# Schedule tightening: group-norm and fill slots, a later retention wait before the merge, the kept post-norm bank moved to the vector engine, and earlier first weight splits

A Trainium2 kernel in raw Bass, reviewed for correctness before it was run.

## The reference

~~~python
import jax, jax.numpy as jnp
from jax import lax
import numpy as np
D_MODEL = 1024
BATCH = 1
SEQ = 512
DEPTH = 1
CHUNK = 64
Q_BLOCK = 128
SB_HEADS = 8
SB_HEAD_DIM = 64
SB_WIDTH = SB_HEADS * SB_HEAD_DIM
RET_HEADS = 4
RET_KEY_DIM = 128
RET_VALUE_DIM = 128
RET_QK_WIDTH = RET_HEADS * RET_KEY_DIM
RET_V_WIDTH = RET_HEADS * RET_VALUE_DIM
D_FF = 4 * D_MODEL
RMS_EPS = 1e-6
GN_EPS = 1e-5
ROPE_BASE = 10000.0
SPLIT_SIZES = (SB_WIDTH, SB_WIDTH, SB_WIDTH,
               RET_QK_WIDTH, RET_QK_WIDTH, RET_V_WIDTH, RET_V_WIDTH,
               D_MODEL, D_MODEL)
SPLIT_POINTS = tuple(int(p) for p in np.cumsum(SPLIT_SIZES)[:-1])
W_IN_COLS = int(sum(SPLIT_SIZES))
kernel_name = "sandwich_macaron_stickbreak_retention_hybrid"
def rms_norm(x, g):
    xf = x.astype(jnp.float32)
    y = xf * lax.rsqrt(jnp.mean(xf * xf, axis=-1, keepdims=True) + RMS_EPS)
    return (y * g.astype(jnp.float32)).astype(x.dtype)
def swiglu(h, w_gate, w_up, w_down):
    return (jax.nn.silu(h @ w_gate) * (h @ w_up)) @ w_down
def rotary(x, pos):
    half = x.shape[-1] // 2
    inv_freq = ROPE_BASE ** (-jnp.arange(half, dtype=jnp.float32) / half)
    ang = pos[:, None] * inv_freq[None, :]
    cos = jnp.cos(ang)[None, :, None, :]
    sin = jnp.sin(ang)[None, :, None, :]
    x1, x2 = x[..., :half], x[..., half:]
    return jnp.concatenate([x1 * cos - x2 * sin, x1 * sin + x2 * cos], axis=-1)
def stick_breaking_attention(q, k, v):
    seq = q.shape[1]
    scale = q.shape[-1] ** -0.5
    outs = []
    for i in range(seq // Q_BLOCK):
        start, end = i * Q_BLOCK, (i + 1) * Q_BLOCK
        qb = q[:, start:end]
        kb = k[:, :end]
        vb = v[:, :end]
        z = jnp.einsum('bqhd,bkhd->bhqk', qb, kb) * scale
        t_pos = start + jnp.arange(Q_BLOCK)
        s_pos = jnp.arange(end)
        causal = s_pos[None, :] < t_pos[:, None]
        log_keep = jnp.where(causal, jax.nn.log_sigmoid(-z), 0.0)
        suffix = lax.cumsum(log_keep, axis=3, reverse=True)
        between = jnp.concatenate(
            [suffix[..., 1:], jnp.zeros_like(suffix[..., :1])], axis=-1)
        w = jnp.where(causal, jnp.exp(jax.nn.log_sigmoid(z) + between), 0.0)
        outs.append(jnp.einsum('bhqk,bkhd->bqhd', w, vb))
    return jnp.concatenate(outs, axis=1)
def retention_chunkwise(q, k, v, log_gamma):
    b, seq, h, dk = q.shape
    dv = v.shape[-1]
    n = seq // CHUNK
    qc = q.reshape(b, n, CHUNK, h, dk)
    kc = k.reshape(b, n, CHUNK, h, dk)
    vc = v.reshape(b, n, CHUNK, h, dv)
    idx = jnp.arange(CHUNK, dtype=jnp.float32)
    diff = idx[:, None] - idx[None, :]
    inner_decay = jnp.where(diff[None] >= 0,
                            jnp.exp(jnp.maximum(diff, 0.0)[None] * log_gamma[:, None, None]),
                            0.0)
    scores = jnp.einsum('bnchd,bnmhd->bnhcm', qc, kc) * inner_decay
    inner = jnp.einsum('bnhcm,bnmhe->bnche', scores, vc)
    k_decay = jnp.exp((CHUNK - 1 - idx)[:, None] * log_gamma[None, :])
    chunk_kv = jnp.einsum('bnmhd,bnmhe->nbhde', kc * k_decay[None, None, :, :, None], vc)
    chunk_decay = jnp.exp(CHUNK * log_gamma)[None, :, None, None]
    def step(state, kv):
        return chunk_decay * state + kv, state
    _, prev_states = lax.scan(step, jnp.zeros((b, h, dk, dv), jnp.float32), chunk_kv)
    q_decay = jnp.exp((idx + 1.0)[:, None] * log_gamma[None, :])
    cross = jnp.einsum('bnchd,nbhde->bnche', qc * q_decay[None, None, :, :, None], prev_states)
    return (inner + cross).reshape(b, seq, h, dv)
def head_group_norm(o):
    mu = jnp.mean(o, axis=-1, keepdims=True)
    var = jnp.mean(jnp.square(o - mu), axis=-1, keepdims=True)
    return (o - mu) * lax.rsqrt(var + GN_EPS)
def setup_inputs(seed: int = 0) -> dict:
    key = jax.random.key(seed)
    ks = jax.random.split(key, 20)
    def dense(k, fan_in, fan_out):
        return jax.random.normal(k, (DEPTH, fan_in, fan_out), jnp.float32) * fan_in ** -0.5
    def gain(k):
        return 1.0 + 0.02 * jax.random.normal(k, (DEPTH, D_MODEL), jnp.float32)
    return {
        "x": jax.random.normal(ks[0], (BATCH, SEQ, D_MODEL), jnp.float32),
        "g_ffn1_pre": gain(ks[1]),
        "g_ffn1_post": gain(ks[2]),
        "w_ffn1_gate": dense(ks[3], D_MODEL, D_FF),
        "w_ffn1_up": dense(ks[4], D_MODEL, D_FF),
        "w_ffn1_down": dense(ks[5], D_FF, D_MODEL),
        "g_mix_pre": gain(ks[6]),
        "w_in": dense(ks[7], D_MODEL, W_IN_COLS),
        "w_proj_sb": dense(ks[8], SB_WIDTH, D_MODEL),
        "w_proj_ret": dense(ks[9], RET_V_WIDTH, D_MODEL),
        "w_out": dense(ks[10], D_MODEL, D_MODEL),
        "g_mix_post": gain(ks[11]),
        "g_ffn2_pre": gain(ks[12]),
        "g_ffn2_post": gain(ks[13]),
        "w_ffn2_gate": dense(ks[14], D_MODEL, D_FF),
        "w_ffn2_up": dense(ks[15], D_MODEL, D_FF),
        "w_ffn2_down": dense(ks[16], D_FF, D_MODEL),
    }
def reference(x, g_ffn1_pre, g_ffn1_post, w_ffn1_gate, w_ffn1_up, w_ffn1_down,
              g_mix_pre, w_in, w_proj_sb, w_proj_ret, w_out, g_mix_post,
              g_ffn2_pre, g_ffn2_post, w_ffn2_gate, w_ffn2_up, w_ffn2_down):
    b, seq, _ = x.shape
    f32 = jnp.float32
    pos = jnp.arange(seq, dtype=f32)
    log_gamma = jnp.log(1.0 - 2.0 ** (-5.0 - jnp.arange(RET_HEADS, dtype=f32)))
    for l in range(DEPTH):
        h = rms_norm(x, g_ffn1_pre[l])
        x = x + 0.5 * rms_norm(swiglu(h, w_ffn1_gate[l], w_ffn1_up[l], w_ffn1_down[l]),
                               g_ffn1_post[l])
        h = rms_norm(x, g_mix_pre[l])
        proj = h @ w_in[l]
        (q_sb, k_sb, v_sb, q_r, k_r, v_r, g_r,
         gate_sb, gate_ret) = jnp.split(proj, SPLIT_POINTS, axis=-1)
        shp_sb = (b, seq, SB_HEADS, SB_HEAD_DIM)
        o_sb = stick_breaking_attention(q_sb.reshape(shp_sb).astype(f32),
                                        k_sb.reshape(shp_sb).astype(f32),
                                        v_sb.reshape(shp_sb).astype(f32))
        o_sb = o_sb.reshape(b, seq, SB_WIDTH).astype(x.dtype)
        shp_qk = (b, seq, RET_HEADS, RET_KEY_DIM)
        qr = rotary(q_r.reshape(shp_qk).astype(f32), pos)
        kr = rotary(k_r.reshape(shp_qk).astype(f32), pos) * RET_KEY_DIM ** -0.5
        vr = v_r.reshape(b, seq, RET_HEADS, RET_VALUE_DIM).astype(f32)
        o_r = head_group_norm(retention_chunkwise(qr, kr, vr, log_gamma))
        o_r = (o_r.reshape(b, seq, RET_V_WIDTH) * jax.nn.silu(g_r.astype(f32))).astype(x.dtype)
        merged = (jax.nn.sigmoid(gate_sb) * (o_sb @ w_proj_sb[l])
                  + jax.nn.sigmoid(gate_ret) * (o_r @ w_proj_ret[l]))
        x = x + rms_norm(merged @ w_out[l], g_mix_post[l])
        h = rms_norm(x, g_ffn2_pre[l])
        x = x + 0.5 * rms_norm(swiglu(h, w_ffn2_gate[l], w_ffn2_up[l], w_ffn2_down[l]),
                               g_ffn2_post[l])
    return x
_drawn_inputs = setup_inputs
def setup_inputs(seed=0):
    import zlib
    import numpy as np
    out = dict(_drawn_inputs(seed))
    spreads = {}
    factors = {'g_ffn1_pre': 2.904,
     'g_ffn1_post': 4.391,
     'g_mix_post': 11.022,
     'g_ffn2_pre': 19.849,
     'g_ffn2_post': 33.831}
    for name, (base, spread) in spreads.items():
        noise = np.random.default_rng([zlib.crc32(name.encode()), seed]).standard_normal(out[name].shape)
        drawn = base * np.exp(spread * noise) if base else spread * noise
        out[name] = __import__('jax').numpy.asarray(drawn.astype(out[name].dtype))
    for name, factor in factors.items():
        out[name] = (out[name] * factor).astype(out[name].dtype)
    return out
~~~

## The kernel before

This version passed the check below.

Parts that the change does not touch are left out, as marked.

~~~python
from contextlib import ExitStack
import numpy as np
import concourse.bass as bass
from concourse import mybir
ALU = mybir.AluOpType
ACT = mybir.ActivationFunctionType
F32 = mybir.dt.float32
F32R = mybir.dt.float32r
P = 128
T = 512
D = 1024
KD = D // P
TT = T // P
FF = 4096
NF = FF // P
SBH, SBD = 8, 64
RH, RD = 4, 128
PAIRS = SBH * SBD // P
RMS_EPS, GN_EPS = 1e-6, 1e-5
ARENA = 212832
UNIT = KD * P
SLOTS = 4
AHEAD = 2
U_UP1 = 0
U_DOWN1 = U_UP1 + 2 * NF
U_V = U_DOWN1 + NF
U_HEADS = U_V + 8
U_MERGE = U_HEADS + 5 * PAIRS
U_OUT = U_MERGE + 4 * KD
U_UP2 = U_OUT + KD
U_DOWN2 = U_UP2 + 2 * NF
U_END = U_DOWN2 + NF
C_QSB, C_KSB, C_VSB, C_QR, C_KR, C_VR, C_GR, C_GATE_SB, C_GATE_RET = 0, 4, 8, 12, 16, 20, 24, 28, 36
IDENT, ONES, MEAN, NEG_TRI, NEG_ONES, EPS = 0, 128, 256, 384, 512, 640
CONST_COLS = 642
def constants():
# ... lines 37 to 43 left out
    c[:, EPS] = RMS_EPS
    c[:, EPS + 1] = GN_EPS
    log_gamma = np.log(1.0 - 2.0 ** (-5.0 - np.arange(RH)))
    lag = np.arange(T)[None, :] - p[:, None]
    decay = np.where(lag[:, None] >= 0, np.exp(np.maximum(lag, 0)[:, None] * log_gamma[None, :, None]), 0.0)
    decay = (decay * RD ** -0.5).astype(np.float32)
    half = RD // 2
    inv = (np.float32(10000.0) ** (-np.arange(half, dtype=np.float32) / np.float32(half))).astype(np.float32)
    ang = (np.arange(T, dtype=np.float32)[None, :] * inv[:, None]).astype(np.float32)
    cos, sin = np.cos(ang.astype(np.float64)), np.sin(ang.astype(np.float64))
    rope = np.stack([np.concatenate([cos, cos]), np.concatenate([sin, -sin])], 1).astype(np.float32)
    return c, decay, rope
FILLS = [("q", 0), ("k", 0)]
for _p in range(PAIRS):
    FILLS += [("qr", _p), ("kr", _p)] + ([("q", _p + 1), ("k", _p + 1)] if _p + 1 < PAIRS else []) + [("g", _p)]
FILL_COL = {"q": C_QSB, "k": C_KSB, "qr": C_QR, "kr": C_KR, "g": C_GR}
def schedule_heads():
    tiles = [(p, hh, b) for p in range(PAIRS) for hh in range(3) for b in reversed(range(TT))]
    fill = [("mm", f, k) for f in range(len(FILLS)) for k in range(KD)]
    fill += [("gate", j, k) for j in range(2) for k in range(KD)]
    per_pair = 12
    gn_at = {4: "a", 5: "b", 6: "c", 8: "d", 9: "e", 11: "f"}
    groups = []
    for n in range(len(tiles) + 12):
        group = []
        if n < len(tiles):
            group.append(("z", tiles[n]))
        if 2 <= n < len(tiles) + 2 and tiles[n - 2][1] < 2:
            group.append(("s", tiles[n - 2]))
        if 4 <= n < len(tiles) + 4:
            group.append(("o", tiles[n - 4]))
        p, r = n // per_pair, n % per_pair
        if r == 11 and p < PAIRS:
            group.append(("sb_out", p))
        if p >= 1 and r in gn_at:
            group.append(("gn_" + gn_at[r], p - 1))
        groups.append(group)
    lead, last = 2 * KD, per_pair * PAIRS - 6
    need = (len(FILLS) - 1) * KD
    events, at = fill[:lead], lead
    for n, group in enumerate(groups):
        events += group
        upto = lead + (need - lead) * (n + 1) // last if n < last else (
            need + (len(fill) - need) * (n + 1 - last) // (len(groups) - last))
        events += fill[at:upto]
        at = upto
    return events
def build(nc, x, gains, w_gate1, w_up1, w_down1, w_in, w_proj_sb, w_proj_ret, w_out,
          w_gate2, w_up2, w_down2, const, decay_t, rope_t, out):
    with ExitStack() as ctx:
        base = -(-nc.sbuf_base // 32) * 32
        ctx.enter_context(nc.sbuf_tensor("arena", [P, ARENA // 4], F32))
        top = [0]
        def place(name, shape, dt=F32, at=None):
            size = -(-int(np.prod(shape[1:])) * 4 // 32) * 32
            off = top[0] if at is None else at
            if at is None:
                top[0] += size
            assert off + size <= ARENA, (name, off + size)
# ... lines 103 to 116 left out
        r_all, _ = place("r_all", [P, T])
        decay, _ = place("decay", [P, RH, T])
        rope, _ = place("rope", [P, 2, T])
        region = top[0]
# ... lines 121 to 123 left out
        gate_s, e = place("gate_s", [P, 2, T], at=e)
        ys, e2 = place("ys", [P, KD, T], at=region)
        sq, e2 = place("sq", [P, 3, T], at=e2)
        acc, e2 = place("acc", [P, T], at=e2)
# ... lines 128 to 141 left out
        gn_t, e3 = place("gn_t", [P, T], at=e3)
        oe = ARENA - 4 * PAIRS * T * 4
        assert e3 <= oe
        o_sb_hi, e4 = place("o_sb_hi", [P, PAIRS, T], F32R, at=oe)
        o_sb_lo, e4 = place("o_sb_lo", [P, PAIRS, T], F32R, at=e4)
        o_r_hi, e4 = place("o_r_hi", [P, RH, T], F32R, at=e4)
        o_r_lo, e4 = place("o_r_lo", [P, RH, T], F32R, at=e4)
        me = e2
        m_hi, e5 = place("m_hi", [P, KD, T], F32R, at=me)
# ... lines 151 to 155 left out
        ps = ctx.enter_context(nc.psum_tensor("ps", [P, 8, T], F32))
        def sem(name):
            return ctx.enter_context(nc.semaphore(name))
# ... lines 159 to 164 left out
        gate_scaled, silu_done, a_done, a_hi_done, a_lo_done = (
            sem("gate_scaled"), sem("silu_done"), sem("a_done"), sem("a_hi_done"), sem("a_lo_done"))
        y_ready, y_kept, ysq_ready, yacc_done, y_scaled = (
            sem("y_ready"), sem("y_kept"), sem("ysq_ready"), sem("yacc_done"), sem("y_scaled"))
        stat_done, ms_ready, std_ready, rstd_ready = sem("stat_done"), sem("ms_ready"), sem("std_ready"), sem("rstd_ready")
        diag_ready, r_ready, r_all_ready = sem("diag_ready"), sem("r_ready"), sem("r_all_ready")
# ... lines 171 to 180 left out
        gn_copied, gn_mean, gn_centred, gn_squared, gn_var, gn_std, gn_silu = (
            sem("gn_copied"), sem("gn_mean"), sem("gn_centred"), sem("gn_squared"), sem("gn_var"), sem("gn_std"),
            sem("gn_silu"))
        gn_v, or_hi_done, or_lo_done = sem("gn_v"), sem("or_hi_done"), sem("or_lo_done")
        branch_scaled, sig_done, tm_done, m_done, m_hi_done, m_lo_done = (
            sem("branch_scaled"), sem("sig_done"), sem("tm_done"), sem("m_done"), sem("m_hi_done"), sem("m_lo_done"))
        out_t, out_stored = sem("out_t"), sem("out_stored")
        out_copied = [sem("out_copied_v"), sem("out_copied_s")]
        def wait(eng, s, value):
            if isinstance(value, int) and value <= 0:
                return
            eng.wait_ge(s, value)
# ... lines 193 to 201 left out
        s_tiles = [e[1] for e in events if e[0] == "s"]
        assert o_tiles == score_tiles and s_tiles == sb_tiles
        R_POST, R_PRE = 4, 5
        Y_ORDER = (R_POST, 0, 1, 2, 3, 5, 6, 7)
        O_SB, O_RET, FILL = 4, 5, 6
        GATE_BANK = (6, 7)
        def merge_bank(par, j):
            return ((6, 7, 0, 1), (2, 3, 4, 5))[par][j]
        def half_units(stage_unit):
# ... lines 211 to 264 left out
        def _(pe):
# ... lines 266 to 273 left out
            def bank_read(i):
# ... lines 275 to 277 left out
                else:
                    pe.wait_ge(w_ret, ret_tiles.index(tile) + 1)
            def product(bank, w_at, src_hi, src_lo, first, last, m=slice(None)):
                (slot, col) = w_at
                wh, wl = w_hi[:, slot, col:col + P], w_lo[:, slot, col:col + P]
# ... lines 283 to 285 left out
            def unit(u, slot, bank, hi, lo, nk=KD, each_k=None, midway=None):
                pe.wait_ge(w_lo_done, u + 1)
                for k in range(nk):
# ... lines 289 to 292 left out
                    last = product(bank, (slot, k * P), hi[:, k, :], lo[:, k, :], k == 0, k == nk - 1)
                last.then_inc(unit_done, 1)
            def token_sums(bank, squares, first, last):
                for j in range(TT):
                    mm = pe.matmul(ps[:, bank, j:j + 1], squares[:, j * P:(j + 1) * P], c(ONES, 1),
# ... lines 298 to 303 left out
            def post_stats(i):
                pe.wait_ge(y_kept, i + 1)
                pe.wait_ge(yacc_done, 6 * (i + 1))
                token_sums(R_POST, acc[:, :], True, False)
                pe.wait_ge(ysq_ready, KD * (i + 1))
                token_sums(R_POST, sq[:, (KD - 1) % 3, :], False, True).then_inc(stat_done, 1)
                spread(2 * i + 1, R_POST)
            def pre_sums(i):
                pe.wait_ge(xacc_v, 4 * (i + 1))
                token_sums(R_PRE, ys[:, 1, :], True, True).then_inc(stat_done, 1)
            def ffn(fi, u0):
                def up(i, j):
# ... lines 316 to 331 left out
                with pe.Fori(1, NF // 2) as turn:
                    i = turn * 2
                    for j in range(2):
                        up(i, j)
                def down(f, slot, banks, first=False, last=False):
                    pe.wait_ge(w_lo_done, f + u0 + 2 * NF + 1)
                    pe.wait_ge(a_lo_done, f + NF * fi + 1)
# ... lines 339 to 352 left out
                for f in range(NF - 3, NF):
                    down(f, f % SLOTS, Y_ORDER, last=(f == NF - 1))
            pe.wait_ge(const_in, 16)
            pe.wait_ge(gains_in, 16 * 6)
# ... lines 357 to 366 left out
            for kind in range(2):
                for j in range(4):
                    u = U_V + 4 * kind + j
                    pe.wait_ge(w_lo_done, u + 1)
                    for kk in range(2):
                        k = 2 * j + kk
                        if kind == 0:
                            pe.wait_ge(h_lo_done, KD + k + 1)
                        if kind == 0 and k == KD - 2:
                            pre_sums(1)
                        if kind == 0 and k == KD - 1:
                            spread(2, R_PRE)
                        for t in range(TT):
                            tok = slice(t * P, (t + 1) * P)
                            wc = slice(kk * T, (kk + 1) * T)
                            bank = ps[:, 4 * kind + t, :]
                            if k == 0 and 4 * kind + t == R_PRE:
                                pe.wait_ge(r_all_ready, 3)
                            pe.matmul(bank, h_hi[:, k, tok], w_hi[:, u % SLOTS, wc], start=(k == 0), stop=False)
                            pe.matmul(bank, h_hi[:, k, tok], w_lo[:, u % SLOTS, wc], start=False, stop=False)
                            mm = pe.matmul(bank, h_lo[:, k, tok], w_hi[:, u % SLOTS, wc], start=False,
                                           stop=(k == KD - 1))
                            if k == KD - 1 and t < TT - 1:
                                mm.then_inc(v_ready, 1)
                    mm.then_inc(unit_done, 1)
            nz = ns = no = 0
            for ev in events:
# ... lines 394 to 406 left out
                elif ev[0] == "z":
                    p, hh, b = ev[1]
                    W = T - b * P
                    if b == TT - 1 and hh == 0:
                        pe.wait_ge(q_lo_done, 2 * p + 2)
                    if b == TT - 1 and hh == 2:
                        pe.wait_ge(rope_done, 2 * p + 2)
                    if nz >= 4:
# ... lines 415 to 428 left out
                elif ev[0] == "s":
                    p, hh, b = ev[1]
                    W = T - b * P
# ... lines 432 to 441 left out
                elif ev[0] == "o":
                    p, hh, b = ev[1]
                    W = T - b * P
                    if hh < 2:
                        pe.wait_ge(w_masked, sb_tiles.index(ev[1]) + 1)
                        if hh == 0 and b == TT - 1 and p:
                            pe.wait_ge(osb_lo_done, p)
                        o = ps[hh * SBD:(hh + 1) * SBD, O_SB, b * P:T]
                        vv = v_sb[:, b, p * P + hh * SBD:p * P + (hh + 1) * SBD]
                    else:
                        pe.wait_ge(w_ret, ret_tiles.index(ev[1]) + 1)
                        if b == TT - 1 and p:
                            pe.wait_ge(gn_std, p)
                        o = ps[:, O_RET, b * P:T]
                        vv = v_r[:, b, p * P:(p + 1) * P]
                    pe.matmul(o, vv, wt[:, no % 4, 0:W], start=(b == TT - 1), stop=True,
                              skip_group_check=True).then_inc(o_done, 1)
                    no += 1
                elif ev[0] == "gate":
                    j, k = ev[1], ev[2]
                    if k == 0:
                        pe.wait_ge(w_lo_done, U_MERGE + j + 1)
                        evacuated(len(FILLS) - 2 + j)
                    mm = product(GATE_BANK[j], (j, k * P), h_hi[:, k, :], h_lo[:, k, :], k == 0, k == KD - 1)
                    if k == KD - 1:
                        mm.then_inc(unit_done, 1)
                elif ev[0] == "gn_b":
                    pe.wait_ge(gn_copied, ev[1] + 1)
                    pe.matmul(ps[:, O_RET, :], c(MEAN), gn_t[:, :], start=True, stop=True).then_inc(gn_mean, 1)
                elif ev[0] == "gn_d":
                    pe.wait_ge(gn_squared, ev[1] + 1)
                    pe.matmul(ps[:, O_RET, :], c(MEAN), gn_t[:, :], start=True, stop=True).then_inc(gn_var, 1)
            pe.wait_ge(osb_lo_done, PAIRS)
            pe.wait_ge(or_lo_done, RH)
            def merge(d, par, waits, first=0):
                for j, (hi, lo, nk) in enumerate(((h_hi, h_lo, KD), (h_hi, h_lo, KD),
                                                  (o_sb_hi, o_sb_lo, PAIRS), (o_r_hi, o_r_lo, RH))):
                    if j < first:
                        continue
                    if waits and j < 2:
                        pe.wait_ge(branch_scaled, d * 2 - 3 + j)
                    if waits and j >= 2:
                        pe.wait_ge(tm_done, d * 2 - 5 + j)
                    unit(d * 4 + U_MERGE + j, j, merge_bank(par, j), hi, lo, nk)
            merge(0, 0, False, first=2)
            merge(1, 1, False)
            with pe.Fori(1, KD // 2) as turn:
                d = turn * 2
                for par in range(2):
                    merge(d + par, par, True)
            for d in range(KD):
                if d == 0:
                    pe.wait_ge(tm_done, 2 * KD)
                unit(U_OUT + d, d % SLOTS, d, m_hi, m_lo, each_k=(m_lo_done, 0) if d == 0 else None)
            post_stats(1)
            ffn(1, U_UP2)
            post_stats(2)
            for n in range(2 * TT):
                half, t = n // TT, n % TT
                for j in range(4):
                    k = 4 * half + j
                    if t == 0 and k % 2 == 0:
                        pe.wait_ge(x_ready, 2 * KD + k // 2 + 1)
                    elif t == 0:
                        pe.wait_ge(x_ready_v, k // 2 + 1)
# ... lines 507 to 509 left out
        def _(act_eng):
            act_eng.dma_start(cst[:, 0:CONST_COLS], const).then_inc(const_in, 16)
            for i, g in enumerate(gains):
                act_eng.dma_start(g_tok[i * KD:(i + 1) * KD, :], g.rearrange("(k p) -> k p", p=P)).then_inc(gains_in, 16)
            for t in (0, 2):
                act_eng.dma_start(x_tok[:, t, :], x[t * P:(t + 1) * P, :]).then_inc(x_in[t], 16)
            act_eng.dma_start(decay[:, :, :], decay_t).then_inc(tables_in, 16)
            act_eng.dma_start(rope[:, :, :], rope_t).then_inc(tables_in, 16)
            def split(u, slot, turn, cols=UNIT):
                act_eng.wait_ge(raw_full[slot], turn * 16 + 16)
                wait(act_eng, unit_done, u - (SLOTS - 1))
                act_eng.activation(w_hi[:, slot, 0:cols], w_raw[:, slot, 0:cols], ACT.Copy).then_inc(w_hi_done, 1)
            def split_u(u):
                if u < U_END:
                    split(u, u % SLOTS, u // SLOTS, unit_cols(u))
            def root(n, src):
                act_eng.activation(std[:, :], src, ACT.Sqrt, bias=cst[:, EPS:EPS + 1],
                                   scale=1.0 / D).then_inc(std_ready, 1)
            def post_norm(i, ready, raw_stream):
                for q, d in enumerate(Y_ORDER):
                    ready(q, d)
                    if q >= 3:
                        act_eng.wait_ge(yacc_done, 6 * i + max(q - 3, 1))
                    act_eng.activation(sq[:, q % 3, :], ps[:, d, :], ACT.Square).then_inc(ysq_ready, 1)
                    if q == 0:
                        act_eng.activation(ys[:, d, :], ps[:, d, :], ACT.Copy).then_inc(y_kept, 1)
                if raw_stream:
                    act_eng.wait_ge(ms_ready, i + 1)
                    root(2 * i + 1, ms[:, :])
                else:
                    act_eng.wait_ge(stat_done, 2 * i + 2)
                    root(2 * i + 1, ps[:, R_POST, 0:TT])
                keep_r(2 * i + 1)
            def stream_in(i, ready):
                for k in range(KD + 1):
                    if k < KD:
                        ready(k)
                        act_eng.activation(h_hi[:, k, :], xs[:, k, :], ACT.Copy, scale=gcol[:, 2 * i, k:k + 1]
                                           ).then_inc(h_hi_done, 1)
                    if k >= 1:
                        act_eng.activation(ys[:, k - 1, :], xs[:, k - 1, :], ACT.Square).then_inc(xsq_ready, 1)
            def pre_root(i):
                act_eng.wait_ge(stat_done, 2 * i + 1)
                root(2 * i, ps[:, R_PRE, 0:TT])
            def keep_r(n):
                act_eng.wait_ge(r_ready, n + 1)
                act_eng.activation(r_all[:, :], ps[:, R_POST if n % 2 else R_PRE, :], ACT.Copy
                                   ).then_inc(r_all_ready, 1)
            def ffn_out(fi, ud):
# ... lines 559 to 564 left out
            def ffn(fi, u0):
# ... lines 566 to 568 left out
                def step(f, j, turn):
                    for q in range(2):
                        v = 2 * j + q + AHEAD
                        split(f * 2 + u0 + q + AHEAD, v % SLOTS, turn + v // SLOTS)
                        if q == 0:
                            silu(f, j)
                def part(f, par):
                    act_eng.wait_ge(a_done, f + NF * fi + 1)
                    wait(act_eng, unit_done, f + u0 + 2 * NF - 1)
                    act_eng.activation(a_hi[:, par, :], act[:, f, :], ACT.Copy).then_inc(a_hi_done, 1)
                split_u(u0 + AHEAD)
                split_u(u0 + AHEAD + 1)
# ... lines 581 to 587 left out
                with act_eng.Fori(1, NF // 2) as i:
                    for j in range(2):
                        step(i * 2 + j, j, i + u0 // SLOTS)
                ud = u0 + 2 * NF
                split_u(ud + AHEAD)
                part(1, 1)
                with act_eng.Fori(0, (NF - 4) // SLOTS) as i:
                    for j in range(1, SLOTS + 1):
                        v = j + AHEAD
                        split(i * 4 + ud + v, v % SLOTS, i + ud // SLOTS + v // SLOTS)
                        part(i * 4 + j + 1, (j + 1) % 2)
                for f in range(NF - 3, NF):
                    split_u(ud + f + AHEAD)
                    if f + 1 < NF:
                        part(f + 1, (f + 1) % 2)
            def part0(fi):
                act_eng.wait_ge(a_done, NF * fi + 1)
                act_eng.activation(a_hi[:, 0, :], act[:, 0, :], ACT.Copy).then_inc(a_hi_done, 1)
            for k in range(1, KD, 2):
                act_eng.wait_ge(xt_done, k + 1)
                act_eng.activation(xs[:, k, :], ps[:, k, :], ACT.Copy).then_inc(x_copied[1], 1)
            split_u(0)
            split_u(1)
            act_eng.wait_ge(gains_ok, 1)
            stream_in(0, lambda k: act_eng.wait_ge(x_copied[k % 2], k // 2 + 1))
            ffn(0, U_UP1)
            post_norm(0, ffn_out(0, U_DOWN1), True)
            stream_in(1, lambda k: act_eng.wait_ge(x_ready, k + 1))
            split_u(U_V + AHEAD)
            split_u(U_V + AHEAD + 1)
            split_u(U_V + AHEAD + 2)
            pre_root(1)
            split_u(U_V + AHEAD + 3)
            keep_r(2)
            act_eng.wait_ge(rstd_ready, 2 + 1)
            for kind in range(2):
                for j in range(4 if kind else 0):
                    split_u(U_V + 4 * kind + j + AHEAD)
                for t in (1, 3):
                    dst = v_sb if kind == 0 else v_r
                    if t < 3:
                        act_eng.wait_ge(v_ready, 3 * kind + t + 1)
                    else:
                        act_eng.wait_ge(unit_done, U_V + 4 * kind + 4)
                    act_eng.activation(dst[:, t, :], ps[:, 4 * kind + t, :], ACT.Copy, scale=r_tok[:, t:t + 1]
                                       ).then_inc(v_copied, 1)
            act_eng.preload_act_table_set("natural_log_exp_and_others")
            nz = nl = nw = chain = 0
            for ev in events:
                if ev[0] == "mm" and ev[2] == 0:
                    split_u(U_HEADS + ev[1] + AHEAD)
                if ev[0] == "gate" and ev[2] == 0:
                    split_u(U_MERGE + ev[1] + AHEAD)
                if ev[0] == "mm" and ev[2] == KD - 1:
                    f = ev[1]
                    kind, s = FILLS[f]
                    if kind in ("q", "k"):
                        j = "qk".index(kind)
                        act_eng.wait_ge(q_scaled, 2 * s + j + 1)
                        if s >= 2:
                            act_eng.wait_ge(z_ready, 12 * (s - 2) + 8)
                        act_eng.activation(qk_hi[:, s % 2, j, :], proj_t[:, :], ACT.Copy).then_inc(q_hi_done, 1)
                elif ev[0] == "z":
                    p, hh, b = ev[1]
                    W = T - b * P
# ... lines 653 to 664 left out
                elif ev[0] == "s":
                    p, hh, b = ev[1]
                    W = T - b * P
# ... lines 668 to 672 left out
                elif ev[0] == "sb_out":
                    p = ev[1]
                    act_eng.wait_ge(o_done, 12 * p + 8)
                    act_eng.activation(o_sb_hi[:, p, :], ps[:, O_SB, :], ACT.Copy).then_inc(osb_hi_done, 1)
                elif ev[0] == "gn_a":
                    p = ev[1]
                    act_eng.wait_ge(o_done, 12 * (p + 1))
                    wait(act_eng, or_lo_done, p)
                    act_eng.activation(gn_t[:, :], ps[:, O_RET, :], ACT.Copy).then_inc(gn_copied, 1)
                elif ev[0] == "gn_c":
                    act_eng.wait_ge(gn_centred, ev[1] + 1)
# ... lines 684 to 692 left out
                elif ev[0] == "gn_f":
                    p = ev[1]
                    act_eng.wait_ge(gn_v, 3 * p + 3)
                    act_eng.activation(o_r_hi[:, p, :], gn_t[:, :], ACT.Copy).then_inc(or_hi_done, 1)
            def merge(d, par, waits, first=0):
                for j in range(4):
                    v = j + AHEAD
                    if j >= first:
                        split(d * 4 + U_MERGE + v, v % SLOTS, d + U_MERGE // SLOTS + v // SLOTS, half_units(v))
                    if j < 2:
                        act_eng.wait_ge(branch_scaled, d * 2 + j + 1)
                        act_eng.activation(sig[:, 2 * par + j, :], sig[:, 2 * par + j, :], ACT.Sigmoid
                                           ).then_inc(sig_done, 1)
                act_eng.wait_ge(m_done, d + 1)
                act_eng.activation(m_hi[:, d, :], tm[:, par, 0, :], ACT.Copy).then_inc(m_hi_done, 1)
            merge(0, 0, False, first=2)
            merge(1, 1, False)
            with act_eng.Fori(1, KD // 2) as turn:
                d = turn * 2
                for par in range(2):
                    merge(d + par, par, True)
            for d in range(KD):
                split_u(U_OUT + d + AHEAD)
# ... lines 716 to 719 left out
            for n in range(1, 2 * TT, 2):
                half, t = n // TT, n % TT
                act_eng.wait_ge(out_t, n + 1)
                act_eng.activation(x_tok[:, t, half * T:(half + 1) * T], ps[:, n, :], ACT.Copy
                                   ).then_inc(out_copied[1], 1)
        @block.vector
        def _(dve):
# ... lines 727 to 741 left out
                diagonal(2 * i, r_tok, 1.0)
                dve.tensor_tensor(r_tok2[:, :], r_tok[:, :], r_tok[:, :], ALU.mult)
            def scale_y(i, k):
                src = ys if k == R_POST else ps
                dve.scalar_tensor_tensor(out=ys[:, k, :], in0=src[:, k, :], scalar=gcol[:, 2 * i + 1, k:k + 1],
                                         in1=r_all[:, :], op0=ALU.mult, op1=ALU.mult).then_inc(y_scaled, 1)
            def stream_lo(i, k):
                dve.wait_ge(h_hi_done, KD * i + k + 1)
                dve.scalar_tensor_tensor(out=h_lo[:, k, :], in0=xs[:, k, :], scalar=gcol[:, 2 * i, k:k + 1],
                                         in1=h_hi[:, k, :].bitcast(F32), op0=ALU.mult, op1=ALU.subtract
                                         ).then_inc(h_lo_done, 1)
            def sum_squares(i):
                for m, k in enumerate((3, 5, 7)):
                    dve.wait_ge(xsq_ready, KD * i + k + 1)
                    wait(dve, xacc_v, 4 * i + m)
                    dve.tensor_tensor(ys[:, 1, :], ys[:, 1, :], ys[:, k, :], ALU.add).then_inc(xacc_v, 1)
                dve.wait_ge(xacc_p, 3 * (i + 1))
                dve.wait_ge(xacc_v, 4 * i + 3)
                dve.tensor_tensor(ys[:, 1, :], ys[:, 1, :], ys[:, 0, :], ALU.add).then_inc(xacc_v, 1)
            def post_norm(i, raw_stream):
                n = 2 * i + 1
                for q in range(1, KD - 1):
                    dve.wait_ge(ysq_ready, KD * i + q + 1)
                    if q > 1:
                        dve.wait_ge(yacc_done, 6 * i + q - 1)
                    dve.tensor_tensor(acc[:, :], sq[:, 0, :] if q == 1 else acc[:, :], sq[:, q % 3, :], ALU.add
                                      ).then_inc(yacc_done, 1)
                if raw_stream:
                    dve.wait_ge(stat_done, n + 1)
                    dve.tensor_tensor(ms[:, :], ps[:, R_POST, 0:TT], r_tok2[:, :], ALU.mult).then_inc(ms_ready, 1)
                dve.wait_ge(std_ready, n + 1)
                dve.reciprocal(rstd[:, :], std[:, :]).then_inc(rstd_ready, 1)
                dve.wait_ge(rstd_ready, n + 1)
                if raw_stream:
                    dve.tensor_tensor(std[:, :], rstd[:, :], r_tok[:, :], ALU.mult).then_inc(ms_ready, 1)
                    dve.wait_ge(ms_ready, i + 2)
                diagonal(n, std if raw_stream else rstd, 0.5 if raw_stream else 1.0)
                dve.wait_ge(r_all_ready, n + 1)
                dve.wait_ge(y_kept, i + 1)
            def into_stream(i):
                for k in range(KD + 3):
                    if k < KD:
                        scale_y(i, k)
                    if k >= 3:
                        stream_lo(i + 1, k - 3)
            def ffn(fi, u0):
# ... lines 788 to 792 left out
                def step(f, j, splits=True):
# ... lines 794 to 799 left out
                    dve.tensor_tensor(act[:, f, :], gate_s[:, j, :], ps[:, 2 * j + 1, :], ALU.mult
                                      ).then_inc(a_done, 1)
                def part(f, par):
                    dve.wait_ge(a_hi_done, f + NF * fi + 1)
                    dve.tensor_tensor(a_lo[:, par, :], act[:, f, :], a_hi[:, par, :].bitcast(F32),
                                      ALU.subtract).then_inc(a_lo_done, 1)
                split_u(u0 + AHEAD)
# ... lines 807 to 817 left out
                with dve.Fori(1, NF // 2) as turn:
                    i = turn * 2
                    for j in range(2):
                        step(i + j, j)
                ud = u0 + 2 * NF
                split_u(ud + AHEAD)
                part(1, 1)
                with dve.Fori(0, (NF - 4) // SLOTS) as turn:
                    i = turn * SLOTS
                    for j in range(1, SLOTS + 1):
                        split(i + ud + j + AHEAD, (j + AHEAD) % SLOTS)
                        part(i + j + 1, (j + 1) % 2)
                for f in range(NF - 3, NF):
                    split_u(ud + f + AHEAD)
                    if f + 1 < NF:
                        part(f + 1, (f + 1) % 2)
            dve.wait_ge(gains_t, 1)
            dve.tensor_copy(gcol[:, :, :].rearrange("p g k -> p (g k)"), ps[:, 0, 0:6 * KD]).then_inc(gains_ok, 1)
            for k in range(0, KD, 2):
                dve.wait_ge(xt_done, k + 1)
                dve.tensor_copy(xs[:, k, :], ps[:, k, :]).then_inc(x_copied[0], 1)
            split_u(0)
            split_u(1)
            dve.wait_ge(gains_ok, 1)
            for k in range(KD):
                if k % 2:
                    dve.wait_ge(x_copied[1], k // 2 + 1)
                stream_lo(0, k)
            ffn(0, U_UP1)
            post_norm(0, True)
            into_stream(0)
            split_u(U_V + AHEAD)
            split_u(U_V + AHEAD + 1)
            sum_squares(1)
            split_u(U_V + AHEAD + 2)
            pre_rstd(1)
            split_u(U_V + AHEAD + 3)
            for kind in range(2):
                for j in range(4 if kind else 0):
                    split_u(U_V + 4 * kind + j + AHEAD)
                for t in (0, 2):
                    dst = v_sb if kind == 0 else v_r
                    dve.wait_ge(v_ready, 3 * kind + t + 1)
                    dve.tensor_scalar(dst[:, t, :], ps[:, 4 * kind + t, :], r_tok[:, t:t + 1], None, ALU.mult
# ... lines 862 to 868 left out
            for ev in events:
                if ev[0] == "mm" and ev[2] == 0:
                    split_u(U_HEADS + ev[1] + AHEAD)
                if ev[0] == "gate" and ev[2] == 0:
                    split_u(U_MERGE + ev[1] + AHEAD)
                if ev[0] == "mm" and ev[2] == KD - 1:
                    f = ev[1]
                    kind, s = FILLS[f]
# ... lines 877 to 904 left out
                elif ev[0] == "z":
                    p, hh, b = ev[1]
                    W = T - b * P
# ... lines 908 to 938 left out
                elif ev[0] == "gn_f":
                    p = ev[1]
                    dve.wait_ge(or_hi_done, p + 1)
                    dve.tensor_tensor(o_r_lo[:, p, :], gn_t[:, :], o_r_hi[:, p, :].bitcast(F32), ALU.subtract
                                      ).then_inc(or_lo_done, 1)
            def merge(d, par, waits, first=0):
                for j in range(4):
                    v = j + AHEAD
                    if j >= first:
                        split(d * 4 + U_MERGE + v, v % SLOTS, half_units(v))
                    if j < 2:
                        dve.wait_ge(unit_done, d * 4 + U_MERGE + j + 1)
                        if waits:
                            dve.wait_ge(tm_done, d * 2 - 3 + j)
                        dve.tensor_tensor(sig[:, 2 * par + j, :], ps[:, merge_bank(par, j), :], r_all[:, :], ALU.mult
                                          ).then_inc(branch_scaled, 1)
                    if j >= 2:
                        dve.wait_ge(unit_done, d * 4 + U_MERGE + j + 1)
                        dve.wait_ge(sig_done, d * 2 + j - 1)
                        if waits and j == 2:
                            dve.wait_ge(m_lo_done, d - 1)
                        dve.tensor_tensor(tm[:, par, j - 2, :], sig[:, 2 * par + j - 2, :], ps[:, merge_bank(par, j), :],
                                          ALU.mult).then_inc(tm_done, 1)
                dve.wait_ge(tm_done, d * 2 + 2)
                dve.tensor_tensor(tm[:, par, 0, :], tm[:, par, 0, :], tm[:, par, 1, :], ALU.add).then_inc(m_done, 1)
                dve.wait_ge(m_hi_done, d + 1)
                dve.tensor_tensor(m_lo[:, d, :], tm[:, par, 0, :], m_hi[:, d, :].bitcast(F32), ALU.subtract
                                  ).then_inc(m_lo_done, 1)
            merge(0, 0, False, first=2)
# ... lines 968 to 978 left out
            for k in range(KD):
                scale_y(2, k)
                if k % 2 == 1:
                    dve.wait_ge(y_scaled, 2 * KD + k + 1)
                    dve.tensor_tensor(xs[:, k, :], xs[:, k, :], ys[:, k, :], ALU.add).then_inc(x_ready_v, 1)
            for n in range(0, 2 * TT, 2):
                half, t = n // TT, n % TT
# ... lines 986 to 988 left out
        def _(pool):
            def residual(i, step=1):
                for k in range(0, KD, step):
                    pool.wait_ge(y_scaled, KD * i + k + 1)
                    pool.tensor_tensor(xs[:, k, :], xs[:, k, :], ys[:, k, :], ALU.add).then_inc(x_ready, 1)
            def sum_squares(i):
                for m, k in enumerate((2, 4, 6)):
                    pool.wait_ge(xsq_ready, KD * i + k + 1)
                    wait(pool, xacc_p, 3 * i + m)
                    pool.tensor_tensor(ys[:, 0, :], ys[:, 0, :], ys[:, k, :], ALU.add).then_inc(xacc_p, 1)
            sum_squares(0)
            residual(0)
# ... lines 1001 to 1037 left out
_WEIGHTS = ("w_ffn1_gate", "w_ffn1_up", "w_ffn1_down", "w_in", "w_proj_sb", "w_proj_ret", "w_out",
            "w_ffn2_gate", "w_ffn2_up", "w_ffn2_down")
_GAINS = ("g_ffn1_pre", "g_ffn1_post", "g_mix_pre", "g_mix_post", "g_ffn2_pre", "g_ffn2_post")
def kernel(**inputs):
# ... lines 1042 to 1045 left out
    def give(name, a):
        a = np.ascontiguousarray(a)
        arrays[name] = a
        aps[name] = nc.dram_tensor(name, a.shape, F32, kind="ExternalInput").ap()
# ... lines 1050 to 1053 left out
    out = nc.dram_tensor("out", (T, D), F32, kind="ExternalOutput").ap()
# ... lines 1055 to 1059 left out
~~~

## The change

The change shortens stalls at several phase boundaries without altering the arithmetic. The last group-norm stages run one group earlier, and four extra projection steps fill the tensor engine before the first score tile. The tensor engine waits for the retention output only before the product that reads it. The copy of the post-norm bank moves from the scalar to the vector engine, and the first two weight splits are interleaved with the initial copies of `xs`.

~~~diff
--- before.py
+++ after.py
@@ -61,9 +61,9 @@
     tiles = [(p, hh, b) for p in range(PAIRS) for hh in range(3) for b in reversed(range(TT))]
     fill = [("mm", f, k) for f in range(len(FILLS)) for k in range(KD)]
     fill += [("gate", j, k) for j in range(2) for k in range(KD)]
     per_pair = 12
-    gn_at = {4: "a", 5: "b", 6: "c", 8: "d", 9: "e", 11: "f"}
+    gn_at = {4: "a", 5: "b", 6: "c", 7: "d", 8: "e", 10: "f"}
     groups = []
     for n in range(len(tiles) + 12):
         group = []
         if n < len(tiles):
@@ -77,9 +77,9 @@
             group.append(("sb_out", p))
         if p >= 1 and r in gn_at:
             group.append(("gn_" + gn_at[r], p - 1))
         groups.append(group)
-    lead, last = 2 * KD, per_pair * PAIRS - 6
+    lead, last = 2 * KD + 4, per_pair * PAIRS - 6
     need = (len(FILLS) - 1) * KD
     events, at = fill[:lead], lead
     for n, group in enumerate(groups):
         events += group
@@ -471,9 +471,8 @@
                 elif ev[0] == "gn_d":
                     pe.wait_ge(gn_squared, ev[1] + 1)
                     pe.matmul(ps[:, O_RET, :], c(MEAN), gn_t[:, :], start=True, stop=True).then_inc(gn_var, 1)
             pe.wait_ge(osb_lo_done, PAIRS)
-            pe.wait_ge(or_lo_done, RH)
             def merge(d, par, waits, first=0):
                 for j, (hi, lo, nk) in enumerate(((h_hi, h_lo, KD), (h_hi, h_lo, KD),
                                                   (o_sb_hi, o_sb_lo, PAIRS), (o_r_hi, o_r_lo, RH))):
                     if j < first:
@@ -481,8 +480,10 @@
                     if waits and j < 2:
                         pe.wait_ge(branch_scaled, d * 2 - 3 + j)
                     if waits and j >= 2:
                         pe.wait_ge(tm_done, d * 2 - 5 + j)
+                    if not waits and par == 0 and j == 3:
+                        pe.wait_ge(or_lo_done, RH)
                     unit(d * 4 + U_MERGE + j, j, merge_bank(par, j), hi, lo, nk)
             merge(0, 0, False, first=2)
             merge(1, 1, False)
             with pe.Fori(1, KD // 2) as turn:
@@ -530,10 +531,8 @@
                     ready(q, d)
                     if q >= 3:
                         act_eng.wait_ge(yacc_done, 6 * i + max(q - 3, 1))
                     act_eng.activation(sq[:, q % 3, :], ps[:, d, :], ACT.Square).then_inc(ysq_ready, 1)
-                    if q == 0:
-                        act_eng.activation(ys[:, d, :], ps[:, d, :], ACT.Copy).then_inc(y_kept, 1)
                 if raw_stream:
                     act_eng.wait_ge(ms_ready, i + 1)
                     root(2 * i + 1, ms[:, :])
                 else:
@@ -605,10 +604,10 @@
                 act_eng.activation(a_hi[:, 0, :], act[:, 0, :], ACT.Copy).then_inc(a_hi_done, 1)
             for k in range(1, KD, 2):
                 act_eng.wait_ge(xt_done, k + 1)
                 act_eng.activation(xs[:, k, :], ps[:, k, :], ACT.Copy).then_inc(x_copied[1], 1)
-            split_u(0)
-            split_u(1)
+                if k in (1, 3):
+                    split_u(k // 2)
             act_eng.wait_ge(gains_ok, 1)
             stream_in(0, lambda k: act_eng.wait_ge(x_copied[k % 2], k // 2 + 1))
             ffn(0, U_UP1)
             post_norm(0, ffn_out(0, U_DOWN1), True)
@@ -759,8 +758,10 @@
                 dve.wait_ge(xacc_v, 4 * i + 3)
                 dve.tensor_tensor(ys[:, 1, :], ys[:, 1, :], ys[:, 0, :], ALU.add).then_inc(xacc_v, 1)
             def post_norm(i, raw_stream):
                 n = 2 * i + 1
+                dve.wait_ge(ysq_ready, KD * i + 1)
+                dve.tensor_copy(ys[:, R_POST, :], ps[:, R_POST, :]).then_inc(y_kept, 1)
                 for q in range(1, KD - 1):
                     dve.wait_ge(ysq_ready, KD * i + q + 1)
                     if q > 1:
                         dve.wait_ge(yacc_done, 6 * i + q - 1)
@@ -835,10 +836,10 @@
             dve.tensor_copy(gcol[:, :, :].rearrange("p g k -> p (g k)"), ps[:, 0, 0:6 * KD]).then_inc(gains_ok, 1)
             for k in range(0, KD, 2):
                 dve.wait_ge(xt_done, k + 1)
                 dve.tensor_copy(xs[:, k, :], ps[:, k, :]).then_inc(x_copied[0], 1)
-            split_u(0)
-            split_u(1)
+                if k in (2, 4):
+                    split_u(k // 2 - 1)
             dve.wait_ge(gains_ok, 1)
             for k in range(KD):
                 if k % 2:
                     dve.wait_ge(x_copied[1], k // 2 + 1)
~~~

## The check

The check is the build for the chip, then a run in the instruction-level simulator with its race detector on. The run must end, and the outputs must be finite and agree with the reference within bounds. The ways it can end:

A. it passes
B. a data race: two accesses to the same memory (SBUF, PSUM or DRAM) that nothing orders, a PSUM bank conflict among them
C. a semaphore race: a wait that different increments can meet, or an increment or clear that is not ordered with a wait and can change what the wait sees
D. deadlock or hang: instructions wait on each other for ever, whether the build finds the cycle, the simulator stops, or the run times out
E. NaN or inf turns up in an output or on the way
F. wrong values: finite, but they differ from the reference by more than the check allows
G. a read of memory that was never written or still holds another tile's data, or an access out of bounds
H. the build refuses the kernel: no space, an operand or instruction that the hardware rules do not allow, or a check of the builder such as low-precision accumulation
I. the chip stops the program with an error

## The review, before the run

**Kept post-norm bank (ACT to DVE).** DVE now runs `dve.wait_ge(ysq_ready, KD * i + 1)` and then copies bank 4 to `ys[:, R_POST, :]`.
- `ysq_ready` rises 8 times per norm and `Y_ORDER[0]` is bank 4. Counts 1, 9 and 17 therefore mean that ACT's Square of that bank has finished.
- ACT waited for PE's write through `ready`, so DVE's read is ordered after it. ACT has moved to bank 0, so there is no bank clash.
- PE overwrites bank 4 only after `pe.wait_ge(y_kept, i + 1)`. `y_kept` still rises once per norm, from one engine.
- `scale_y` reads the copy behind `dve.wait_ge(y_kept, i + 1)`, which now serves as the same-engine wait.
- There is no cycle: the first Square needs nothing from DVE's `post_norm`. ACT first needs `yacc_done` at q = 3, and DVE's copy needs only q = 0.

**Older users of those `ys` bytes.** `ys` starts at `region`, so it shares memory with feed-forward or mixer buffers.
- Norms 0 and 2: the last `down` waits for `a_lo_done` of all 32 parts. That order reaches DVE through PE, ACT and `ysq_ready`.
- Norm 1: the first output unit waits for `m_lo_done` at every k, so all merge work on DVE and ACT is complete.
- Pool's reads in `sum_squares` are covered by DVE's wait on `xacc_p`.

**Moved `or_lo_done` wait (least trusted).** The first merge product, j = 2, now runs before the last `o_r_lo` is known complete.
- It reads only `o_sb_hi` and `o_sb_lo`, guarded by `pe.wait_ge(osb_lo_done, PAIRS)`.
- It writes bank 0, last used by tile 44. PE already waited for that tile's `w_ret` in its `o` event.
- j = 3 has the new guard: `merge(0, 0, False, first=2)` meets `not waits and par == 0 and j == 3`.
- Bank 5, the group-norm bank, is first written by the merge in `merge(1, 1, False)`, after that guard.
- The first `tm` write is no longer ordered behind DVE's own last `gn_f` through PE. That operation reads `gn_t` and `o_r_hi`, and DVE waited for `or_hi_done` before it, so everything older is complete.
- A hazard needs `tm` to overlap `gn_t`, and the placement of `tm` is not shown. `gn_t` ends the head-buffer chain. `m_hi` starts 26 KiB into the region and `m_lo` would end near 58 KiB. About 60 KiB lies before `oe`, so 16 KiB of `sig` and `tm` fits in the first 26 KiB, away from `gn_t`. `m_hi` and `m_lo` are written only after j = 3.

**Group-norm slots.** Letters a to f keep their order at 4, 5, 6, 7, 8, 10.
- Retention `o` events use slots 0 to 3, so bank 5 is free from 4 to 11.
- The next pair's first write waits for `gn_std`, now set earlier.
- `gn_d` needs `gn_squared` from slot 6, and `gn_a` still waits for `or_lo_done`. Every dependency points backwards in the shared event list.

**Fill lead.** New progress is 20 + 132(n+1)//42 against 16 + 136(n+1)//42, so no fill arrives later. Arriving too early is the risk.
- `q` of pair 2 ends at group 19 and needs `z_ready` 8. Pair 3 ends at group 31 and needs 20.
- `qr` of pair 1 ends at group 13, after pair 0's retention scores at groups 8 to 11.
- `g` of pair 1 ends at group 24, after pair 0's `gn_f` at group 22. `g` of pair 2 ends at group 36, after pair 1's at 34.
- The four extra lead steps open fill 2. Its weights are split at fill 0, and its bank depends on fill 0's evacuation, which is earlier in the list.

**Early splits.** ACT splits units 0 and 1 after k = 1 and 3, and DVE after k = 2 and 4.
- DVE's split follows ACT's, and ACT waits only for transposes and `raw_full`.
- Neither gates a transpose, since `gains_ok` is signalled before DVE's loop.
- An overlap of `x_tok` with `w_hi` or `w_lo` would make this unsafe. `x_tok`'s placement is hidden, but there is room for it in the region.

**Numerics.** The moved copy is fp32 to fp32. No product changes its summation order.

Chances: A 86, B 7, C 1, D 3, E 0.5, F 1, G 0.5, H 0.5, I 0.5.
Forecast: A

## The result

The version passed the check.

## Which parts matter

Each of these was run through the same check:

- the change without its part at lines 475 to 485 (from `pe.wait_ge(or_lo_done, RH)`) of the kernel before: passed the check
- the change without its part at lines 534 to 535 (from `if q == 0:`) of the kernel before: failed with a data race ("PsumBankConflict: PSUM bank conflict (core 0): DVE READ(ps) and the earlier Activation READ(ps) both use PSUM bank 4, partitions 0-31, and nothing orders them: the earlier instruction is Activation instruction #197 and engine DVE is only synchronized with Activation instructions through #196. Two engines may not access one 2048-byte PSUM bank within the same 32-partition quadrant at the same time, reads included and whether or not their bytes overlap (here partitions 0-127 on Activation and 0-127 on DVE): the bank is one single-ported RAM per partition a")
- the change without its part at lines 763 to 840 (from `for q in range(1, KD - 1):`) of the kernel before: deadlocked ("DeadlockException: Deadlock detected! / simulate(): machine quiescent with 32 timeline(s) still parked — deadlock: /   core 0 I-207: parked on SemWait { wait: SyncWait { sync_type: semaphore, id: 105, ant_name: Some("w_lo_done"), wait_mode: sem_ge_imm, wait_value: Some(99), wait_reg: None }, receive_overhead_ns: 0 }")

## Why

The full version passed, so the three runs with a part left out show which pieces depend on each other. Two of them bear on the move of the kept post-norm bank.

**Bank 4 changes reader.** ACT squares bank 4 first, because `Y_ORDER` begins with `R_POST`, which is 4. DVE then waits on `dve.wait_ge(ysq_ready, KD * i + 1)`. There are eight increments per norm, so the values are 1, 9 and 17, each the first Square of its norm. By then ACT has no further read of bank 4 queued before PE's overwrite. PE overwrites the bank only behind `pe.wait_ge(y_kept, i + 1)`.

This depends on deleting ACT's Copy. With the `if q == 0:` lines kept, the run failed with a bank conflict: "DVE READ(ps) and the earlier Activation READ(ps) both use PSUM bank 4". DVE was "only synchronized with Activation instructions through #196", and the conflicting one was #197. This fits the code, where the Copy directly follows the Square that raises `ysq_ready`. The two reads conflict even though neither writes, as the Trainium skill's PSUM page states for any two engines on one bank and quadrant.

**The increment must move too.** `y_kept` now comes only from DVE's `tensor_copy`. The run without the part at lines 763 to 840 also undid DVE's early splits, but the missing increment explains its deadlock.
- In code order, PE's `post_stats(i)` starts with the `y_kept` wait, and its `stat_done` increment comes later.
- DVE's `post_norm(0, True)` waits for `stat_done` 2 before its own `y_kept` wait.
- DVE's `split_u(U_V + AHEAD)`, unit 98, comes after `post_norm(0, True)`.
- The last feed-forward split is unit 64 + 31 + 2 = 97, so `w_lo_done` stops at 98.

Nothing supplies `y_kept`, so PE cannot supply the statistics, DVE cannot reach unit 98, and the printed waiter for 99 stays parked. Its engine is not named, and the line calling `post_stats(0)` is left out.

**Same-engine read after write.** `scale_y` reads `ys[:, R_POST, :]`, which DVE itself now writes. The unchanged `dve.wait_ge(y_kept, i + 1)` lies between them. That one engine does both would be no reason to drop it. The read is also ordered through PE, whose `stat_done` follows its own `y_kept` wait and comes before DVE's earlier waits on the statistics; dropping the wait was not run. The Trainium skill's VectorE page says the pipeline flush does not make such a read safe.

**The retention wait.** The first merge product, j = 2, reads, besides its weights, only `o_sb_hi` and `o_sb_lo`, covered by `pe.wait_ge(osb_lo_done, PAIRS)`. Product j = 3 reads the retention output and has the new `pe.wait_ge(or_lo_done, RH)`. `merge(0, 0, False, first=2)` reaches it. Restoring the early wait also passed, so the move is a matter of overlap and not needed for correctness. Omitting the wait altogether was not run.

**Slots and lead.** Retention `o` events fall in slots 0 to 3 of the next pair, and group norm runs from 4 to 10, before that pair's own retention begins writing bank 5 in the following slots 0 to 3. Letters a to f keep their order. Four more lead steps shift fills earlier in a list that PE, ACT and DVE walk in the same order.

**Not settled.** No run isolates the group-norm slots, the lead or the early splits on either engine. For these only the two passes and the reading stand. Several placements, those of `tm`, `x_tok` and the weight buffers among them, are in lines left out.

## On a chip

No run on a chip is shown, and nor is any timing, so whether the new schedule is faster is open. The Trainium skill's ScalarE page describes activations as table approximations with per-function error budgets; no numerical margin is shown, so the margin on a chip is also open.

## The review in hindsight

The forecast was right. The deciding step was "Counts 1, 9 and 17 therefore mean that ACT's Square of that bank has finished", together with the check that `y_kept` "still rises once per norm, from one engine". The two failing runs show why both halves matter: with ACT's Copy kept, two reads of bank 4 conflict; with DVE's copy removed (and its early splits undone), the machine stops.

For the concern named as least trusted, the moved `or_lo_done` wait, the new guard at j = 3 covers the read of the retention output, and the full run reported no race. The run without that move passed as well, so the move does not itself carry the pass.

One argument was weaker than the rest. The separation of `tm` from `gn_t`, and of `x_tok` from the weight buffers, rested on room being available and not on a placement line. Those lines are left out above, and the review said so.

## What to carry to other kernels

When an operation moves between engines, move its deletion, its semaphore increment and its data wait together. Here an operation left behind gave a PSUM bank conflict between two reads, and a missing increment gave a deadlock whose printed waiter named a different semaphore. Check that the new engine's wait covers the old engine's last access to the bank, and keep a wait on the new engine's own write before it reads the result.
